# A change to a kernel

A Trainium2 kernel in Tile. Each change is traced through the code before it is run; then its result is given, and at the end why.

## The inputs

From the reference program:

~~~python
D_MODEL = 1024
BATCH = 1
SEQ = 256
DEPTH = 2
HEAD_DIM = 64
CONV_CH = 256
CONV_WIDTH = 31
DSA_HEADS = 6
MOBA_HEADS = 6
DSA_W = DSA_HEADS * HEAD_DIM
MOBA_W = MOBA_HEADS * HEAD_DIM
MIX_W = CONV_CH + DSA_W + MOBA_W
IDX_HEADS = 4
IDX_DIM = 32
DSA_TOPK = 256
DSA_Q_BLOCK = 128
MOBA_BLOCK = 256
MOBA_TOPK = 3
MOBA_Q_BLOCK = 16
ROPE_THETA = 500000.0
ROPE_FRACTION = 4
N_EXPERTS = 16
N_EXPERT_GROUPS = 4
EXPERTS_PER_GROUP = N_EXPERTS // N_EXPERT_GROUPS
TOP_K = 2
D_EXPERT = 256
EPS = 1e-6
IN_SPLITS = (CONV_CH, CONV_CH, DSA_W, HEAD_DIM, HEAD_DIM, IDX_HEADS * IDX_DIM, IDX_DIM, IDX_HEADS, MOBA_W, MOBA_W, MOBA_W)
IN_W = 2 * CONV_CH + DSA_W + 2 * HEAD_DIM + IDX_HEADS * IDX_DIM + IDX_DIM + IDX_HEADS + 3 * MOBA_W
kernel_name = 'hybrid_conv_dsa_moba_moe_block'
F32 = jnp.float32
_drawn_inputs = setup_inputs
def setup_inputs(seed: int = 0) -> dict:
    key = jax.random.key(seed)
    ks = jax.random.split(key, 18)
    def nrm(k, shape, s):
        return jax.random.normal(k, shape, F32) * s
    return {
        'x': nrm(ks[0], (BATCH, SEQ, D_MODEL), 1.0),
        'c': nrm(ks[1], (BATCH, D_MODEL), 1.0),
        'w_ada': nrm(ks[2], (DEPTH, D_MODEL, 6 * D_MODEL), 0.5 * D_MODEL ** -0.5),
        'b_ada': nrm(ks[3], (DEPTH, 6 * D_MODEL), 0.02),
        'g_mix': 1.0 + nrm(ks[4], (DEPTH, D_MODEL), 0.02),
        'w_in': nrm(ks[5], (DEPTH, D_MODEL, IN_W), D_MODEL ** -0.5),
        'w_dw': nrm(ks[6], (DEPTH, CONV_WIDTH, CONV_CH), CONV_WIDTH ** -0.5),
        'b_dw': nrm(ks[7], (DEPTH, CONV_CH), 0.02),
        'ln_conv_g': 1.0 + nrm(ks[8], (DEPTH, CONV_CH), 0.02),
        'ln_conv_b': nrm(ks[9], (DEPTH, CONV_CH), 0.02),
        'w_o': nrm(ks[10], (DEPTH, MIX_W, D_MODEL), MIX_W ** -0.5),
        'g_ffn': 1.0 + nrm(ks[11], (DEPTH, D_MODEL), 0.02),
        'w_router': nrm(ks[12], (D_MODEL, N_EXPERTS), D_MODEL ** -0.5),
        'b_router': nrm(ks[13], (N_EXPERTS,), 0.01),
        'w_gate': nrm(ks[14], (DEPTH, N_EXPERTS, D_MODEL, D_EXPERT), D_MODEL ** -0.5),
        'w_up': nrm(ks[15], (DEPTH, N_EXPERTS, D_MODEL, D_EXPERT), D_MODEL ** -0.5),
        'w_down': nrm(ks[16], (DEPTH, N_EXPERTS, D_EXPERT, D_MODEL), D_EXPERT ** -0.5),
        'g_final': 1.0 + nrm(ks[17], (D_MODEL,), 0.02),
    }
def setup_inputs(seed=0):
    import zlib
    import numpy as np
    out = dict(_drawn_inputs(seed))
    spreads = {}
    factors = {'b_dw': 2.899, 'ln_conv_g': 2.867, 'ln_conv_b': 4.159, 'g_final': 2.876}
    for name, (base, spread) in spreads.items():
        noise = np.random.default_rng([zlib.crc32(name.encode()), seed]).standard_normal(out[name].shape)
        drawn = base * np.exp(spread * noise) if base else spread * noise
        out[name] = __import__('jax').numpy.asarray(drawn.astype(out[name].dtype))
    for name, factor in factors.items():
        out[name] = (out[name] * factor).astype(out[name].dtype)
    return out
~~~

## The kernel

This version passes the check below. Parts that the changes do not touch are left out, as marked.

~~~python
import math
from contextlib import ExitStack
import concourse.bass as bass
import concourse.tile as tile
from concourse import mybir
from concourse._compat import with_exitstack
from concourse.masks import make_identity
F32 = mybir.dt.float32
F32R = mybir.dt.float32r
BF16 = mybir.dt.bfloat16
I32 = mybir.dt.int32
AF = mybir.ActivationFunctionType
OP = mybir.AluOpType
AX = mybir.AxisListType
ET = mybir.EngineType
PSUM = bass.MemoryType.PSUM
P = 128
DM = 1024
KT = DM // P
SEQ = 256
NT = SEQ // P
DEPTH = 2
HD = 64
CONV_CH = 256
CW = 31
NE = 16
FE = 256
CAP = 64
TAKE = (3, 4)
EPS = 1e-6
NEG = -1.0e30
GONE = -3.0e38
RBIG = 1024.0
TOPK = 64
QSCALE = HD ** -0.5
LSCALE = 32 ** -0.5
RING = 14
UNITS = ("sh1", "sc1", "g1", "sh2", "sc2", "g2")
BLK = 32
IXW = 292
IN_PARTS = {"cu": 0, "cg": 256, "d0": 512, "d1": 768, "q0": 1188, "q1": 1444, "m0": 1700, "m1": 1956}
@with_exitstack
def block_kernel(ctx: ExitStack, tc: tile.TileContext, x, c, w_ada, b_ada, g_mix, w_in, w_dw, b_dw, ln_conv_g,
                 ln_conv_b, w_o, g_ffn, w_router, b_router, w_gate, w_up, w_down, g_final, rope, out):
    nc = tc.nc
    V, S, G, T = nc.vector, nc.scalar, nc.gpsimd, nc.tensor
    cp = ctx.enter_context(tc.tile_pool(name="cp", bufs=1))
    ring = ctx.enter_context(tc.tile_pool(name="ring", bufs=RING))
    sm = ctx.enter_context(tc.tile_pool(name="sm", bufs=2))
    ps = ctx.enter_context(tc.tile_pool(name="ps", bufs=8, space=PSUM))
    cnt = [0]
    def bank(shape, dt=F32):
        cnt[0] += 1
        return ps.tile(shape, dt, tag="bank", name=f"bank{cnt[0]}", bufs=8)
    loads, wt, issued, freed = [], {}, [0], [0]
    def pump():
        while issued[0] < len(loads) and issued[0] - freed[0] < RING:
            key, shape, parts = loads[issued[0]]
            t = ring.tile(shape, F32, tag="w", name=f"w{issued[0]}")
            for dst, src in parts(t):
                nc.sync.dma_start(out=dst, in_=src)
            wt[key] = t
            issued[0] += 1
    def done(*keys):
        for key in keys:
            del wt[key]
            freed[0] += 1
        pump()
    def add_ada(l, *names):
        for nm in names:
            for kq in range(4):
                c0 = UNITS.index(nm) * DM
                src = w_ada[l, kq * 256:(kq + 1) * 256, c0:c0 + DM].rearrange("(k p) n -> p k n", p=P)
                loads.append((("ada", l, nm, kq), [P, 2, DM], lambda t, src=src: [(t, src)]))
    def add_win(l, *names):
        for name in names:
            if name == "ix":
                for kh in range(2):
                    rows = w_in[l, kh * 512:(kh + 1) * 512, :].rearrange("(k p) n -> p k n", p=P)
                    loads.append((("win", l, "ix", kh), [P, 4, IXW],
                                  lambda t, r=rows: [(t[:, :, 0:164], r[:, :, 1024:1188]),
                                                     (t[:, :, 164:IXW], r[:, :, 2212:2340])]))
            else:
                src = w_in[l, :, IN_PARTS[name]:IN_PARTS[name] + 256].rearrange("(k p) n -> p k n", p=P)
                loads.append((("win", l, name), [P, KT, 256], lambda t, src=src: [(t, src)]))
    def add_wo(l):
        for kp in (1, 2, 3, 0):
            src = w_o[l, kp * 256:(kp + 1) * 256, :].rearrange("(k p) n -> p k n", p=P)
            loads.append((("wo", l, kp), [P, 2, DM], lambda t, src=src: [(t, src)]))
    def moe_src(l, pr, nm, h, n=2):
        r = slice(h * (DM // n), (h + 1) * (DM // n))
        if nm == "d":
            src = w_down[l, 2 * pr:2 * pr + 2, :, r].rearrange("e (k p) n -> p e k n", p=P)
        else:
            w = w_gate if nm == "g" else w_up
            src = w[l, 2 * pr:2 * pr + 2, r, :].rearrange("e (k p) f -> p e k f", p=P)
        return [src[:, e] for e in range(2)]
    def add_moe(l):
        for pr in range(NE // 2):
            for h in range(4):
                srcs = [moe_src(l, pr, nm, h, 4) for nm in "gu"]
                loads.append((("gu", l, pr, h), [P, 2, 2, 2, FE],
                              lambda t, srcs=srcs: [(t[:, e, :, w], srcs[w][e]) for e in range(2) for w in range(2)]))
            for h in range(2):
                srcs = moe_src(l, pr, "d", h)
                loads.append((("d", l, pr, h), [P, 2, 2, 512],
                              lambda t, srcs=srcs: [(t[:, e], srcs[e]) for e in range(2)]))
    add_ada(0, "sc1", "sh1")
    for l in range(DEPTH):
        add_win(l, "ix", "cu", "cg", "d0", "d1", "q0", "q1")
# ... lines 111 to 118 left out
        if l + 1 < DEPTH:
            add_ada(l + 1, "sh1")
    ident = cp.tile([P, P], F32, name="ident")
    make_identity(nc, ident)
    causal = cp.tile([P, 3 * P], F32, name="causal")
    tri = cp.tile([P, P], BF16, name="tri")
    ones_b = cp.tile([P, P], BF16, name="ones_b")
    V.memset(ones_b, 1.0)
    mean_d = cp.tile([P, P], F32, name="mean_d")
    V.memset(mean_d, 1.0 / DM)
    mean_c = cp.tile([P, P], F32, name="mean_c")
    V.memset(mean_c, 1.0 / CONV_CH)
    iota_s = cp.tile([P, CAP], F32, name="iota_s")
    desc4 = cp.tile([P, 4], F32, name="desc4")
    low4 = cp.tile([P, 4, 4], F32, name="low4")
# ... lines 134 to 136 left out
    sel2 = cp.tile([P, 2], F32, name="sel2")
# ... lines 138 to 140 left out
    sel17 = cp.tile([P, NE + 1], F32, name="sel17")
    msel = cp.tile([P, 32], F32, name="msel")
    V.memset(msel, 0.0)
    V.memset(msel[:, NE:NE + 1], 1.0 / DM)
    eps_t = cp.tile([P, 1], F32, name="eps_t")
    V.memset(eps_t, EPS)
    xT = cp.tile([P, KT, SEQ], F32, name="xT")
    par = cp.tile([P, 60], F32, name="par")
    NR1 = DEPTH * CW * 2
    wdw = cp.tile([P, NR1], F32, name="wdw")
    bada = cp.tile([P, 96], F32, name="bada")
    ropet = cp.tile([P, NT, 48], F32, name="ropet")
    wr = cp.tile([P, KT, 32], F32, name="wr")
    brt = cp.tile([P, NE], F32, name="brt")
    cB = cp.tile([P, KT, 32], F32, name="cB")
    mod = {}
    with tc.tile_pool(name="ini", bufs=1) as ini:
        rows2 = ini.tile([60, P], F32, name="rows2")
# ... lines 159 to 166 left out
        xin = ini.tile([P, NT, DM], F32, name="xin")
        nc.scalar.dma_start(out=xin, in_=x.rearrange("b (t p) d -> p (b t) d", p=P))
        rows3 = ini.tile([96, P], F32, name="rows3")
        nc.scalar.dma_start(out=rows3, in_=b_ada.rearrange("l (k p) -> (l k) p", p=P))
        rows1 = ini.tile([NR1, P], F32, name="rows1")
# ... lines 172 to 178 left out
        for lo in (0, 2 * P):
            G.affine_select(out=causal[:, lo:lo + P], in_=causal[:, lo:lo + P], compare_op=OP.is_ge, fill=NEG,
                            base=0, pattern=[[-1, P]], channel_multiplier=1)
        trif = ini.tile([P, P], F32, name="trif")
        G.memset(trif, 1.0)
        G.affine_select(out=trif, in_=trif, compare_op=OP.is_gt, fill=0.0, base=0, pattern=[[1, P]],
                        channel_multiplier=-1)
        V.tensor_copy(tri, trif)
        G.iota(iota_s, pattern=[[1, CAP]], base=-int(RBIG), channel_multiplier=0,
               allow_small_or_imprecise_dtypes=True)
        G.iota(desc4, pattern=[[-1, 4]], base=4, channel_multiplier=0, allow_small_or_imprecise_dtypes=True)
        V.tensor_add(sel17, ident[:, 0:17], ident[:, 32:49])
        V.tensor_add(sel17, sel17, ident[:, 64:81])
        V.tensor_add(sel17, sel17, ident[:, 96:113])
        V.tensor_scalar(brt, brt, 0.5, None, OP.add)
        pst = bank([P, 384])
        T.transpose(pst[:, 0:60], rows2, ident[:60, :60])
        V.tensor_copy(par, pst[:, 0:60])
        cT = par[:, 44:52]
        cth = sm.tile([P, KT], F32, name="cth")
        S.activation(cth, cT, AF.Tanh, scale=0.5)
        ca = sm.tile([P, KT], F32, name="ca")
        V.scalar_tensor_tensor(out=ca, in0=cth, scalar=1.0, in1=cT, op0=OP.add, op1=OP.mult)
        V.tensor_scalar(cB, ca[:, :, None].to_broadcast([P, KT, 32]), 0.5, None, OP.mult)
        for kp in range(KT // 2):
            pt = bank([P, 2, SEQ])
            for i in range(2):
                for t in range(NT):
                    T.transpose(pt[:, i, t * P:(t + 1) * P], xin[:, t, (2 * kp + i) * P:(2 * kp + i + 1) * P], ident)
            V.tensor_copy(xT[:, 2 * kp:2 * kp + 2, :], pt)
        pst = bank([P, 384])
        T.transpose(pst[:, 128:128 + 96], rows3, ident[:96, :96])
        T.transpose(pst[:, 256:256 + NR1], rows1, ident[:NR1, :NR1])
        V.tensor_copy(bada, pst[:, 128:128 + 96])
        V.tensor_copy(wdw, pst[:, 256:256 + NR1])
    def warm(func, src):
        t = sm.tile([P, 1], F32, name="warm", tag="warm", bufs=2)
        S.activation(t, src[:, 0:1], func, bias=eps_t, scale=0.0)
    class Ada:
        def __init__(self, l, nm):
            self.l, self.nm, self.pa, self.kq = l, nm, None, 0
        def part(self):
# ... lines 221 to 223 left out
            W = wt["ada", self.l, self.nm, kq]
# ... lines 225 to 231 left out
            if self.kq == 4:
                self.ev = sm.tile([P, 512], F32, name="adaev", tag="adaev", bufs=1)
                S.copy(self.ev, self.pa)
        def finish(self):
            l, nm = self.l, self.nm
            pc = bank([P, 4, 2])
            for b in range(4):
                T.matmul(pc[:, b, :], self.ev[:, b * P:(b + 1) * P], sel2, start=True, stop=True)
            t = sm.tile([P, KT], F32, name=f"{nm}_{l}", tag=nm)
            o = 48 * l + 8 * UNITS.index(nm)
            V.tensor_tensor(t.rearrange("p (h b) -> p h b", h=2), pc.rearrange("p b h -> p h b"),
                            bada[:, o:o + 8].rearrange("p (h b) -> p h b", h=2), OP.add)
            if nm in ("sc1", "sc2"):
                gcol = (0 if nm == "sc1" else 16) + 8 * l
                V.scalar_tensor_tensor(out=t, in0=t, scalar=1.0, in1=par[:, gcol:gcol + 8], op0=OP.add, op1=OP.mult)
            mod[nm, l] = t
    class Fill:
        def __init__(self, *units):
            self.steps = []
            for i, (l, nm) in enumerate(units):
                a = Ada(l, nm)
                s = [a.part] * 4
                if i > 0:
                    s.insert(2, prev.finish)
                self.steps += s
                prev = a
            self.steps.append(prev.finish)
        def take(self, n=100):
            while n > 0 and self.steps:
                step = self.steps.pop(0)
                step()
                n -= 1
    class Norm:
        def __init__(self, *tiles):
            self.pn = None
            self.tiles = (lambda: sm.tile([P, SEQ], F32, name="sq", tag="sq", bufs=2), *tiles)
        def add(self, k):
            if self.pn is None:
                self.pn, self.n = bank([P, NT]), 0
            sq = self.tiles[k % len(self.tiles)]()
            S.activation(sq, xT[:, k, :], AF.Square)
            for t in range(NT):
                T.matmul(self.pn[:, t:t + 1], sq[:, t * P:(t + 1) * P], mean_d[:, 0:1],
                         start=(self.n == 0 and t == 0), stop=(self.n == KT - 1 and t == NT - 1),
                         skip_group_check=True)
            self.n += 1
        def rstd(self):
            std = sm.tile([P, NT], F32, name="nstd", tag="std")
            S.activation(std, self.pn, AF.Sqrt, bias=eps_t)
            V.reciprocal(std, std)
            rd = sm.tile([P, NT, P], F32, name="rd", tag="rs", bufs=1)
            for t in range(NT):
                V.tensor_scalar(rd[:, t, :], ident, std[:, t:t + 1], float(DM), OP.mult, OP.mult)
            self.rs = bank([P, SEQ])
            T.matmul(self.rs, mean_d, rd.rearrange("p t n -> p (t n)"), start=True, stop=True)
    class Router:
        def __init__(self, wk, l):
            self.wk = wk
            a2, sh2 = mod["sc2", l], mod["sh2", l]
            self.w = sm.tile([P, KT, 32], F32, name="wrp", tag="wrp", bufs=1)
            V.tensor_tensor(self.w, wr, a2[:, :, None].to_broadcast([P, KT, 32]), OP.mult)
            tb = sm.tile([P, 512], F32, name="tlb", tag="adaev", bufs=1)[:, 0:KT * NE]
            tb = tb.rearrange("p (k e) -> p k e", e=NE)
            V.tensor_tensor(tb, wr[:, :, 0:NE], sh2[:, :, None].to_broadcast([P, KT, NE]), OP.mult)
            self.tl = sm.tile([P, NE], F32, name="tls", tag="tls", bufs=1)
            V.tensor_reduce(self.tl, tb.rearrange("p k e -> p e k"), AX.X, OP.add)
            self.pr = None
        def bias(self):
            pl = bank([P, NE])
            T.matmul(pl, mean_d, self.tl, start=True, stop=True)
            self.lb = sm.tile([P, NE], F32, name="lb", tag="lb", bufs=1)
            S.activation(self.lb, pl, AF.Copy, scale=float(DM))
        def add(self, k):
            if self.pr is None:
                self.pr = bank([P, SEQ])
            if k == KT - 1:
                sq = sm.tile([P, SEQ], F32, name="sq", tag="sq", bufs=2)
            elif k % 2:
                sq = self.wk.tile([P, 2, SEQ], F32, name="sq", tag="t2k", bufs=3)[:, 0, :]
            else:
                sq = self.wk.tile([P, 3 * P], F32, name="sq", tag="sx", bufs=4)[:, 0:SEQ]
            S.activation(sq, xT[:, k, :], AF.Square)
            j = 32 * (k % 4)
            T.matmul(self.pr[j:j + 32, :], self.w[:, k, :], xT[:, k, :], start=(k < 4), stop=False)
            T.matmul(self.pr[j:j + 32, :], msel, sq, start=False, stop=(k >= 4))
    def residual(pa, k, g, norm):
        V.scalar_tensor_tensor(out=xT[:, k, :], in0=pa, scalar=g[:, k:k + 1], in1=xT[:, k, :], op0=OP.mult, op1=OP.add)
        norm.add(k)
    def split(wk, w, shape):
        WH = wk.tile(shape, F32R, name="WH", tag="WH", bufs=4)
        WL = wk.tile(shape, F32R, name="WL", tag="WL", bufs=4)
        S.copy(WH, w)
        G.tensor_tensor(WL, w, WH.bitcast(F32), OP.subtract)
        return WH, WL
    def mixers(big, wk, l, norm):
        a1, sh1 = mod["sc1", l], mod["sh1", l]
        rs = norm.rs
        hH = big.tile([P, KT, SEQ], F32R, name="hH", tag="H")
        hL = big.tile([P, KT, SEQ], F32R, name="hL", tag="L")
        for k in range(KT):
            t = wk.tile([P, SEQ], F32, name="ht", tag="ht")
            V.scalar_tensor_tensor(out=t, in0=xT[:, k, :], scalar=a1[:, k:k + 1], in1=rs, op0=OP.mult, op1=OP.mult)
            S.activation(hH[:, k, :], t, AF.Identity, bias=sh1[:, k:k + 1])
            V.scalar_tensor_tensor(out=hL[:, k, :], in0=t, scalar=sh1[:, k:k + 1], in1=hH[:, k, :].bitcast(F32),
                                   op0=OP.add, op1=OP.subtract)
        QK = big.tile([P, 10, SEQ], F32, name="QK")
        VV = big.tile([P, NT, 7 * HD], F32, name="VV")
        def w_rows(name, k):
            if name == "ix":
                return wt["win", l, "ix", k // 4][:, k % 4:k % 4 + 2, :]
            return wt["win", l, name][:, k:k + 2, :]
        def proj(name, w=256):
# ... lines 344 to 349 left out
            for kh in range(4):
                WH, WL = split(wk, w_rows(name, 2 * kh), [P, 2, w])
                for kk in range(2):
                    k = 2 * kh + kk
                    for t in range(NT):
                        tt = slice(t * P, (t + 1) * P)
                        first = k == 0 and (w > 256 or t == 0)
                        last = k == KT - 1 and (w > 256 or t == NT - 1)
                        T.matmul(pts[t], hH[:, k, tt], WH[:, kk, :], start=first, stop=False)
                        T.matmul(pts[t], hH[:, k, tt], WL[:, kk, :], start=False, stop=False)
                        T.matmul(pts[t], hL[:, k, tt], WH[:, kk, :], start=False, stop=last)
                if name == "ix" and kh % 2 == 1:
                    done(("win", l, "ix", kh // 2))
            if name != "ix":
                done(("win", l, name))
            return pp
        def proj_T(name):
            pp = bank([P, 2, SEQ])
            for kh in range(4):
                WH, WL = split(wk, w_rows(name, 2 * kh), [P, 2, 256])
                for kk in range(2):
                    k = 2 * kh + kk
                    for cc in range(2):
                        cs = slice(cc * P, (cc + 1) * P)
                        T.matmul(pp[:, cc, :], WH[:, kk, cs], hH[:, k, :], start=(k == 0 and cc == 0), stop=False)
                        T.matmul(pp[:, cc, :], WH[:, kk, cs], hL[:, k, :], start=False, stop=False)
                        T.matmul(pp[:, cc, :], WL[:, kk, cs], hH[:, k, :], start=False, stop=(k == KT - 1 and cc == 1))
            done(("win", l, name))
            return pp
        def rope_in_place(buf, c0, nh, dh, half, o):
# ... lines 380 to 384 left out
            ta = wk.tile(shp, F32, name="ropa", tag="ropa", bufs=1)
            tb = wk.tile(shp, F32, name="ropb", tag="ropb", bufs=1)
# ... lines 387 to 391 left out
        def transposes(dst, srcs):
            pt = bank([P, 2, SEQ])
            for i, s in enumerate(srcs):
                for t in range(NT):
                    T.transpose(pt[:, i, t * P:(t + 1) * P], s[:, t, :], ident)
            V.tensor_copy(dst, pt[:, 0:len(srcs), :])
        def t2k(shape, name):
            return wk.tile(shape, F32, name=name, tag="t2k", bufs=3)
        SEG = ((0, P), (P, 3 * P))
        def score_mm(pairs):
            for dst, q, k in pairs:
                T.matmul(dst[:, 0:P], q[:, 0:P], k[:, 0:P], start=True, stop=True)
            for dst, q, k in pairs:
                T.matmul(dst[:, P:3 * P], q[:, P:2 * P], k[:, 0:2 * P], start=True, stop=True)
        def select_keys(iw):
            acc = big.tile([P, 3 * P], F32, name="isc")
            pls = [bank([P, 3 * P]) for _ in range(4)]
            score_mm([(pls[h], QK[32 * h:32 * h + 32, 4, :], QK[32 * h:32 * h + 32, 5, :]) for h in range(4)])
            for h in range(4):
                rl = wk.tile([P, 3 * P], F32, name="rl", tag="sx", bufs=4)
# ... lines 412 to 416 left out
            m8 = sm.tile([P, NT, 8], F32, name="m8", tag="m8")
# ... lines 418 to 425 left out
        class Pair:
            def __init__(self, q, k, va, vb, mask, dst):
                self.a = (q, k, va, vb, mask, dst)
            def score(self):
                q, k, _, _, mask, _ = self.a
                scs = [bank([P, 3 * P]) for _ in range(2)]
                score_mm([(scs[i], q[64 * i:64 * i + 64], k[64 * i:64 * i + 64]) for i in range(2)])
                nm = sm.tile([P, 4], F32, name="nm", tag="nm")
                sums = sm.tile([P, 4], F32, name="sums", tag="sums")
                self.prs = []
                for i in range(2):
                    pr = wk.tile([P, 3 * P], F32, name="pr", tag="sx", bufs=4)
                    for t, (lo, hi) in enumerate(SEG):
                        u = 2 * i + t
                        V.tensor_tensor_reduce(out=pr[:, lo:hi], in0=scs[i][:, lo:hi], in1=mask[:, lo:hi],
                                               scale=-QSCALE, scalar=3.0e38, op0=OP.add, op1=OP.min,
                                               accum_out=nm[:, u:u + 1])
                        S.activation(pr[:, lo:hi], pr[:, lo:hi], AF.Exp, bias=nm[:, u:u + 1], scale=-1.0,
                                     accum_out=sums[:, u:u + 1])
                    self.prs.append(pr)
                V.reciprocal(sums, sums)
                for i in range(2):
                    for t, (lo, hi) in enumerate(SEG):
                        u = 2 * i + t
                        V.tensor_scalar(self.prs[i][:, lo:hi], self.prs[i][:, lo:hi], sums[:, u:u + 1], None, OP.mult)
            def flip(self):
                self.pts = []
                for i in range(2):
                    ptp = bank([P, 3 * P])
                    for b in range(3):
                        T.transpose(ptp[:, b * P:(b + 1) * P], self.prs[i][:, b * P:(b + 1) * P], ident)
                    pT = wk.tile([P, 3 * P], F32, name="pT", tag="pT")
                    if i == 0:
                        S.copy(pT, ptp)
                    else:
                        V.tensor_copy(pT, ptp)
                    self.pts.append(pT)
            def value(self):
                _, _, va, vb, _, dst = self.a
                po = bank([P, SEQ])
                for i, v in enumerate((va, vb)):
                    T.matmul(po[64 * i:64 * i + 64, :], v[0], self.pts[i][:, 0:2 * P], start=True, stop=False)
                for i, v in enumerate((va, vb)):
                    T.matmul(po[64 * i:64 * i + 64, P:2 * P], v[1], self.pts[i][:, 2 * P:3 * P], start=False,
                             stop=True)
                S.copy(yH[:, dst, :], po)
                V.tensor_tensor(yL[:, dst, :], po, yH[:, dst, :].bitcast(F32), OP.subtract)
        def heads(name, nrope, tail=None):
            pp = proj(name)
            pb = t2k([P, NT, 256], "pb")
            if tail is None:
                S.copy(pb, pp)
            else:
                S.copy(pb[:, :, 0:64 * nrope], pp[:, :, 0:64 * nrope])
                S.copy(tail, pp[:, :, 64 * nrope:256])
            rope_in_place(pb, 0, nrope, HD, 8, 0)
            return pb
        def flip2(dst, pb):
            transposes(dst, [pb[:, :, 0:128], pb[:, :, 128:256]])
# ... lines 485 to 490 left out
        ik4 = wk.tile([P, NT, P], F32, name="ik4", tag="kdup", bufs=1)
        V.tensor_copy(ik4.rearrange("p t (r d) -> p t r d", r=4),
                      pi[:, :, None, 128:160].to_broadcast([P, NT, 4, 32]))
        iw = sm.tile([P, NT, 4], F32, name="iw", tag="iw")
# ... lines 495 to 500 left out
        S.activation(sg, pg, AF.Tanh, scale=0.5)
        ca_ = big.tile([P, 2, CW - 1 + SEQ], F32, name="cva")
        V.memset(ca_[:, :, 0:CW - 1], 0.0)
        V.scalar_tensor_tensor(out=ca_[:, :, CW - 1:], in0=sg, scalar=1.0, in1=pu, op0=OP.add, op1=OP.mult)
        vd = [VV[:, t, 0:HD] for t in range(NT)]
        dsa = [Pair(QK[:, i, :], QK[:, 3, :], vd, vd, sel, 2 + i) for i in range(3)]
        blk = []
        for i in range(3):
# ... lines 509 to 513 left out
        kd = wk.tile([P, NT, P], F32, name="kd", tag="kdup", bufs=1)
        V.tensor_copy(kd.rearrange("p t (r d) -> p t r d", r=2), p1[:, :, None, 128:192].to_broadcast([P, NT, 2, HD]))
        p2 = heads("q0", 4)
        flip2(QK[:, 0:2, :], p0)
        p3 = heads("q1", 4)
        transposes(QK[:, 2:4, :], [p1[:, :, 0:128], kd])
        early = Fill((l, "g1"), (l, "sh2"))
        early.take(9)
        flip2(QK[:, 6:8, :], p2)
        dsa[0].score()
        p4 = heads("m0", 4)
        early.take()
        flip2(QK[:, 8:10, :], p3)
        dsa[1].score()
        dsa[0].flip()
        pp = proj("m1")
        yH = big.tile([P, KT, SEQ], F32R, name="yH", tag="H")
        yL = big.tile([P, KT, SEQ], F32R, name="yL", tag="L")
        S.copy(VV[:, :, HD:HD + 256], pp)
        dsa[0].value()
        flip2(QK[:, 4:6, :], p4)
        dsa[1].flip()
        dsa[2].score()
        early = Fill((l, "sc2"))
        early.take(3)
        dsa[1].value()
        early.take(1)
        blk[0].score()
        dsa[2].flip()
        early.take()
        router = Router(wk, l)
        dsa[2].value()
        pos = [bank([P, 2, SEQ]) for _ in range(KT // 2)]
        nk = [0]
        def out_part(k):
            ki = nk[0]
            for n in range(KT):
                if n % 4 == 0:
                    WH, WL = split(wk, wt["wo", l, k // 2][:, k % 2, n * P:(n + 4) * P], [P, 512])
                ns = slice((n % 4) * P, (n % 4 + 1) * P)
                po = pos[n // 2][:, n % 2, :]
                T.matmul(po, WH[:, ns], yH[:, k, :], start=(ki == 0 and n % 2 == 0), stop=False)
                T.matmul(po, WH[:, ns], yL[:, k, :], start=False, stop=False)
                T.matmul(po, WL[:, ns], yH[:, k, :], start=False, stop=(ki == KT - 1 and n % 2 == 1))
            nk[0] += 1
            if k % 2 == 1:
                done(("wo", l, k // 2))
        cy = big.tile([P, 2, SEQ], F32, name="cvy")
        hw = wk.tile([P, 2 * CW], F32, name="hw", tag="hw", bufs=1)
        V.tensor_scalar(hw, wdw[:, l * 2 * CW:(l + 1) * 2 * CW], 0.5, None, OP.mult)
        for cc in range(2):
            bcol = par[:, 32 + 2 * l + cc:33 + 2 * l + cc]
            for tp in range(CW):
                w = hw[:, 2 * tp + cc:2 * tp + cc + 1]
                src = ca_[:, cc, tp:tp + SEQ]
                if tp == 0:
# ... lines 570 to 573 left out
        out_part(2)
        blk[0].flip()
        blk[1].score()
        pm = bank([P, SEQ])
# ... lines 578 to 582 left out
        S.activation(cs, yc, AF.Square)
        router.bias()
        out_part(3)
        blk[0].value()
        blk[1].flip()
        blk[2].score()
        pv = bank([P, SEQ])
        for cc in range(2):
            T.matmul(pv, mean_c, cs[:, cc, :], start=(cc == 0), stop=(cc == 1))
        rsd = wk.tile([P, SEQ], F32, name="rsd", tag="ht")
        S.activation(rsd, pv, AF.Sqrt, bias=eps_t)
        V.reciprocal(rsd, rsd)
        V.tensor_tensor(yc, yc, rsd[:, None, :].to_broadcast([P, 2, SEQ]), OP.mult)
        for cc in range(2):
# ... lines 597 to 599 left out
        S.activation(th, yc, AF.Tanh, scale=0.5)
        V.scalar_tensor_tensor(out=yc, in0=th, scalar=1.0, in1=yc, op0=OP.add, op1=OP.mult)
        S.activation(yH[:, 0:2, :], yc, AF.Copy, scale=0.5)
        V.scalar_tensor_tensor(out=yL[:, 0:2, :], in0=yc, scalar=0.5, in1=yH[:, 0:2, :].bitcast(F32), op0=OP.mult,
                               op1=OP.subtract)
        out_part(4)
        blk[1].value()
        blk[2].flip()
        out_part(5)
        blk[2].value()
# ... lines 610 to 612 left out
        out_part(1)
        warm(AF.Sqrt, th[:, 0, :])
        nxt = Fill((l, "g2"), *(((l + 1, "sc1"),) if l + 1 < DEPTH else ()))
        nxt.take(1)
        for n in range(KT):
            residual(pos[n // 2][:, n % 2, :], n, mod["g1", l], router)
        return router, nxt
    def route(wk, router, xtp, gH, gL, fill):
        def tmp(shape, nm):
            return wk.tile(shape, F32, name=nm, tag=nm, bufs=1)
        part = wk.tile([P, SEQ], F32, name="part", tag="eth", bufs=1)
        V.tensor_copy(part, router.pr)
        fill(0)
        pl = bank([P, NT, NE + 1])
        for t in range(NT):
            T.matmul(pl[:, t, :], part[:, t * P:(t + 1) * P], sel17, start=True, stop=True)
        std = sm.tile([P, NT], F32, name="std", tag="std")
        S.activation(std, pl[:, :, NE], AF.Sqrt, bias=eps_t)
        warm(AF.Tanh, std)
        fill(1)
        rst = sm.tile([P, NT], F32, name="rst", tag="rst")
        V.reciprocal(rst, std)
        lg = tmp([P, NT, NE], "lg")
        for t in range(NT):
# ... lines 637 to 639 left out
        S.activation(aff, lg, AF.Tanh, scale=0.5)
        bi = tmp([P, NT, NE], "bi")
        V.scalar_tensor_tensor(out=bi, in0=aff, scalar=0.5, in1=brt[:, None, :].to_broadcast([P, NT, NE]), op0=OP.mult,
                               op1=OP.add)
# ... lines 644 to 667 left out
        gtr, eql = (wk.tile([P, FE], F32, name=n, tag="eac")[:, 0:8 * 16].rearrange("p (g a b) -> p g a b", g=8, a=4)
# ... lines 669 to 676 left out
        slb = wk.tile([P, NT, NE], BF16, name="slb", tag="slb", bufs=1)
        V.scalar_tensor_tensor(out=slb.rearrange("p t (g e) -> p (t g) e", e=4), in0=ct, scalar=1.5, in1=ingb,
                               op0=OP.is_lt, op1=OP.mult)
        sl = tmp([P, 8, 4], "sl")
        V.scalar_tensor_tensor(out=sl, in0=ct, scalar=1.5, in1=ingb, op0=OP.is_lt, op1=OP.mult)
        fill(2)
        for h in range(2):
            for t in range(NT):
                hs = slice(h * 512, (h + 1) * 512)
                xs = wk.tile([P, 512], F32, name="xs", tag="yf")
# ... lines 687 to 690 left out
        pk = bank([P, NT + 1, NE])
        T.matmul(pk[:, 0, :], tri, slb[:, 0, :], start=True, stop=True)
        T.matmul(pk[:, 1, :], ones_b, slb[:, 0, :], start=True, stop=False)
        T.matmul(pk[:, 1, :], tri, slb[:, 1, :], start=False, stop=True)
        T.matmul(pk[:, 2, :], ones_b, slb[:, 0, :], start=True, stop=False)
        T.matmul(pk[:, 2, :], ones_b, slb[:, 1, :], start=False, stop=True)
        npair = NE // 2
        cnt2 = pk[:, 2, :].rearrange("p (q b) -> p q b", b=2)
        f = tmp([P, npair], "f")
        V.tensor_scalar(f, cnt2[:, :, 0], BLK + 0.5, None, OP.is_lt)
        fi = wk.tile([1, npair], I32, name="fi", tag="fi", bufs=1)
        V.tensor_copy(fi, f[0:1, :])
        fill(3)
        _, fr = nc.values_load_multi_w_load_instructions(fi[0:1, :], engines=(ET.PE,), min_val=0, max_val=1)
        rk = tmp([P, NT, NE], "rk")
        V.scalar_tensor_tensor(out=rk, in0=slf, scalar=-RBIG, in1=pk[:, 0:NT, :], op0=OP.mult, op1=OP.add)
        rk2 = rk.rearrange("p t (q b) -> p t q b", b=2)
        ky = tmp([P, NT, npair, 4], "ky")
        a32 = tmp([P, NT, npair], "a32")
        fb = f[:, None, :].to_broadcast([P, NT, npair])
        V.tensor_scalar(a32, rk2[:, :, :, 0], float(-BLK), None, OP.add)
        dl = tmp([P, NT, npair], "dl")
        V.scalar_tensor_tensor(out=dl, in0=rk2[:, :, :, 1], scalar=float(-2 * BLK), in1=a32, op0=OP.add,
                               op1=OP.subtract)
        V.tensor_tensor(dl, dl, fb, OP.mult)
        V.tensor_tensor(ky[:, :, :, 0], dl, a32, OP.add)
        V.tensor_copy(ky[:, :, :, 1:3], rk2)
        V.tensor_scalar(ky[:, :, :, 3], rk2[:, :, :, 1], float(-BLK), None, OP.add)
        def gates():
            V.tensor_scalar(aff, aff, 0.5, 0.5, OP.mult, OP.add)
# ... lines 721 to 723 left out
            V.tensor_reduce(gsum[:, :, 0], gt, AX.X, OP.add)
            V.reciprocal(gsum, gsum)
            V.tensor_tensor(gt, gt, gsum.to_broadcast([P, NT, NE]), OP.mult)
            gt2 = gt.rearrange("p t (q b) -> p t q b", b=2)
            gy = tmp([P, NT, npair, 4], "gy")
            V.tensor_copy(gy[:, :, :, 1:3], gt2)
            V.tensor_copy(gy[:, :, :, 3], gt2[:, :, :, 1])
            nf = tmp([P, npair], "nf")
            V.tensor_scalar(nf, f, -1.0, 1.0, OP.mult, OP.add)
            V.tensor_tensor(dl, gt2[:, :, :, 1], fb, OP.mult)
            V.tensor_tensor(a32, gt2[:, :, :, 0], nf[:, None, :].to_broadcast([P, NT, npair]), OP.mult)
            V.tensor_tensor(gy[:, :, :, 0], dl, a32, OP.add)
            return gt, gy
        def flags():
            fl = wk.tile([1, 3 * npair + 1], I32, name="flags", tag="flags", bufs=1)
            nb = tmp([P, npair], "nb")
            V.tensor_scalar(nb, f, float(-BLK), None, OP.mult)
            mx = tmp([1, npair], "mx")
            V.tensor_tensor(mx, cnt2[0:1, :, 1], nb[0:1, :], OP.add)
            V.tensor_tensor(mx, mx, cnt2[0:1, :, 0], OP.max)
            for ch in range(3):
                V.tensor_scalar(fl[:, ch * npair + 1:(ch + 1) * npair + 1], mx, CAP * (ch + 1) + 0.5, None, OP.is_gt)
            m1x = tmp([1, 1], "m1x")
            V.tensor_reduce(m1x, mx, AX.X, OP.max)
# ... lines 748 to 750 left out
    def moe(big, wk, l, router, nxt, nnorm):
        a2, sh2 = mod["sc2", l], mod["sh2", l]
        npair = NE // 2
        last = l + 1 == DEPTH
        if last:
            xtok = big.tile([P, NT, DM], F32, name="xtok", tag="X8", bufs=2)
        gH = big.tile([P, NT, DM], F32R, name="gH")
        gL = big.tile([P, NT, DM], F32R, name="gL")
        xtp = {}
        def fill(i):
            if i > 1:
                nxt.take(TAKE[i - 2])
                return
            for t in range(NT):
                pt = bank([P, 512])
                for j in range(4):
                    T.transpose(pt[:, j * P:(j + 1) * P], xT[:, 4 * i + j, t * P:(t + 1) * P], ident)
                if last:
                    V.tensor_copy(xtok[:, t, i * 512:(i + 1) * 512], pt)
                xtp[i, t] = pt
        ky, gates, flags_, rk, fr = route(wk, router, xtp, gH, gL, fill)
        kyf = ky.rearrange("p t q b -> p t (q b)")
        def onehot(key, D, nb, w):
            V.tensor_tensor(D.rearrange("p t (b s) -> p t b s", s=w),
                            iota_s[:, None, None, 0:w].to_broadcast([P, NT, nb, w]),
                            key[:, :, :, None].to_broadcast([P, NT, nb, w]), OP.is_equal)
        def weigh(g, D, GD, nb, w):
            V.tensor_tensor(GD.rearrange("p t (b s) -> p t b s", s=w),
                            D.bitcast(F32).rearrange("p t (b s) -> p t b s", s=w),
                            g[:, :, :, None].to_broadcast([P, NT, nb, w]), OP.mult)
        def onehot_T(GD, np_, DT, gate):
            pt = bank([P, np_, SEQ])
            for pr in range(np_):
                for t in range(NT):
                    T.transpose(pt[:, pr, t * P:(t + 1) * P], GD[:, t, pr * P:(pr + 1) * P], ident)
            V.tensor_scalar(DT, pt, 0.0, None, OP.is_gt)
            V.tensor_reduce(gate, pt, AX.X, OP.add)
        def gather(XT, D, n, kps):
            for kp in kps:
# ... lines 790 to 796 left out
                for i in range(2):
                    k = 2 * kp + i
                    if kp % 2 == 0:
                        S.activation(XT[:, k, :], pg[:, i, :], AF.Identity, bias=sh2[:, k:k + 1], scale=a2[:, k:k + 1])
                    else:
                        V.tensor_scalar(XT[:, k, :], pg[:, i, :], a2[:, k:k + 1], sh2[:, k:k + 1], OP.mult, OP.add)
        def silu_mul(pgu, th, ac):
            S.activation(th, pgu[:, 0, :], AF.Tanh, scale=0.5)
            V.scalar_tensor_tensor(out=ac, in0=th, scalar=1.0, in1=pgu[:, 0, :], op0=OP.add, op1=OP.mult)
            V.scalar_tensor_tensor(out=ac, in0=ac, scalar=0.5, in1=pgu[:, 1, :], op0=OP.mult, op1=OP.mult)
        def blocks(pr):
            return ((0, BLK, bass.ds(fr[pr], 1)), (BLK, BLK, 0), (2 * BLK, 2 * BLK, 1))
        def expert_up(pr, XT, o, th, ac):
            pgu = bank([P, 2, FE])
            pf = pgu.rearrange("p w f -> p (w f)")
            for k in range(KT):
                W = wt["gu", l, pr, k // 2].rearrange("p e k w f -> p e k (w f)")
                for b0, n, e in blocks(pr):
                    T.matmul(pf[b0:b0 + n, :], XT[:, k, o + b0:o + b0 + n], W[:, e, k % 2, :],
                             start=(k == 0), stop=(k == KT - 1))
                if k % 2 == 1:
                    done(("gu", l, pr, k // 2))
            silu_mul(pgu, th, ac)
        def act_T(ac, aT):
            pt = bank([P, 2, P])
            for f in range(2):
                T.transpose(pt[:, f, :], ac[:, f * P:(f + 1) * P], ident)
            V.tensor_copy(aT, pt)
        def put_down(pd, gate, h, Yh, Yl):
# ... lines 826 to 828 left out
            elif last:
                yf = wk.tile([P, 512], F32, name="yf", tag="yf")
# ... lines 831 to 837 left out
        def expert_down(pr, gate, aT, Yh, Yl):
            for h in range(2):
                W = wt["d", l, pr, h]
                pd = bank([P, 512])
                for f in range(2):
                    for b0, n, e in blocks(pr):
                        T.matmul(pd[b0:b0 + n, :], aT[:, f, b0:b0 + n], W[:, e, f, :], start=(f == 0), stop=(f == 1))
                done(("d", l, pr, h))
                put_down(pd, gate, h, Yh, Yl)
        accs = []
        def combine(DT, Yh, Yl, first=False):
            if last:
                for h in range(2):
                    for t in range(NT):
                        if Yl is None:
                            T.matmul(accs[2 * t + h], DT.bitcast(F32)[:, t * P:(t + 1) * P],
                                     Yh[:, h * 512:(h + 1) * 512], start=False, stop=False, skip_group_check=True)
                            continue
                        for z in (Yh, Yl):
                            T.matmul(accs[2 * t + h], DT[:, t * P:(t + 1) * P], z[:, h * 512:(h + 1) * 512],
                                     start=False, stop=False, skip_group_check=True)
                return
            if first:
                accs.extend(bank([P, 2, SEQ]) for _ in range(KT // 2))
            for k in range(KT):
                for zi, z in enumerate((Yh, Yl)):
                    T.matmul(accs[k // 2][:, k % 2, :], z[:, k * P:(k + 1) * P], DT,
                             start=(first and zi == 0 and k % 2 == 0), stop=(zi == 1), skip_group_check=True)
        def act_tiles():
            return (wk.tile([P, FE], F32, name="eth", tag="eth", bufs=1), wk.tile([P, FE], F32, name="eac", tag="eac"))
        def out_tiles(whole=False):
            aT = wk.tile([P, 2, P], F32, name="eaT", tag="eaT", bufs=1)
            if whole:
                return aT, wk.tile([P, DM], F32, name="Yf", tag="Yh"), None
            return aT, wk.tile([P, DM], F32R, name="Yh", tag="Yh"), wk.tile([P, DM], F32R, name="Yl", tag="Yl")
        engs = (ET.PE, ET.Activation, ET.DVE, ET.Pool)
        def extra(pr, ch, tiles):
            x8, oD, oGD, oDT, rc, ogate, th, ac, aT, Yh, Yl = tiles
            oXT, wbuf = x8[:, 0:KT // 2, :].rearrange("p a (b n) -> p (a b) n", b=2), x8[:, KT // 2:, :]
            def fetch(nm, h):
                v = wbuf.rearrange("p (e a) n -> p e a n", e=2)
                for e, src in enumerate(moe_src(l, pr, nm, h, 4)):
                    nc.gpsimd.dma_start(out=v[:, e], in_=src)
                return v
            V.tensor_scalar(rc[:, :, 0], rk[:, :, 2 * pr], float(-CAP * (ch + 1)), None, OP.add)
            V.tensor_scalar(rc[:, :, 1], rk[:, :, 2 * pr + 1], nb[:, pr:pr + 1], float(-CAP * (ch + 1)), OP.add, OP.add)
            onehot(rc, oD, 2, CAP)
            weigh(gt[:, :, 2 * pr:2 * pr + 2], oD, oGD, 2, CAP)
# ... lines 886 to 888 left out
            for w, nm in enumerate("gu"):
                for k in range(KT):
                    if k % 2 == 0:
                        W = fetch(nm, k // 2)
# ... lines 893 to 897 left out
            for h in range(2):
                pd = bank([P, 512])
                for c in range(2):
                    W = fetch("d", 2 * h + c)
# ... lines 902 to 909 left out
        def if_over(pr, ch, tiles):
            o = ch * npair + 1 + pr
            _, more = nc.values_load_multi_w_load_instructions(fl[0:1, o:o + 1], engines=engs, min_val=0, max_val=1)
            with tc.If(more[0]):
                extra(pr, ch, tiles)
        quads = [{} for _ in range(npair // 2)]
        def prep1(q):
            d = quads[q]
            d["D"] = wk.tile([P, NT, 2 * P], F32R, name="D", tag="D")
            onehot(kyf[:, :, 8 * q:8 * q + 8], d["D"], 8, BLK)
        def prep2(q):
            d = quads[q]
            d["GD"] = wk.tile([P, NT, 2 * P], F32, name="GD", tag="GD", bufs=1)
            weigh(gyf[:, :, 8 * q:8 * q + 8], d["D"], d["GD"], 8, BLK)
        def prep3(q):
            d = quads[q]
            d["DT"] = wk.tile([P, 2, SEQ], F32R, name="DT", tag="DT")
            d["gate"] = sm.tile([P, 2], F32, name="gate", tag="gate")
            onehot_T(d["GD"], 2, d["DT"], d["gate"])
        def prep4(q, kps):
            d = quads[q]
            if "XT" not in d:
                d["XT"] = big.tile([P, KT, 2 * P], F32, name="XT", tag="X8", bufs=2)
            gather(d["XT"], d["D"], 2 * P, kps)
# ... lines 934 to 940 left out
        if last:
            dg = wk.tile([P, KT, P], F32, name="dg", tag="Yh")
            g2b = big.tile([P, DM], F32, name="g2b")
            V.tensor_tensor(dg, ident[:, None, :].to_broadcast([P, KT, P]),
                            mod["g2", l][:, :, None].to_broadcast([P, KT, P]), OP.mult)
            for h in range(2):
                pb = bank([P, 512])
                T.matmul(pb, mean_d, dg[:, 4 * h:4 * h + 4, :], start=True, stop=True)
                S.activation(g2b[:, h * 512:(h + 1) * 512], pb, AF.Copy, scale=float(DM))
        prev = None
        for pr in range(npair):
            q = pr // 2
            more = q + 1 < npair // 2
            if last and pr == npair - 1:
                o = big.tile([P, NT, DM], F32, name="o", tag="X8", bufs=2)
                gfb = wk.tile([P, DM], F32, name="gfb", tag="Yl")
                nc.sync.dma_start(out=gfb, in_=bass.AP(tensor=g_final.tensor, offset=g_final.offset,
                                                       ap=[[0, P], [1, DM]]))
            XT, DT, gate = quads[q]["XT"], quads[q]["DT"], quads[q]["gate"]
            th, ac = act_tiles()
            expert_up(pr, XT, (pr % 2) * P, th, ac)
            if pr % 2 == 0 and more:
                prep1(q + 1)
                prep2(q + 1)
            if prev is not None:
                combine(*prev, pr == 1)
            else:
                nxt.take()
            if prev is None and last:
                accs.extend(bank([P, 512]) for _ in range(4))
                for t in range(NT):
                    for h in range(2):
                        T.matmul(accs[2 * t + h], ident, xtok[:, t, h * 512:(h + 1) * 512], start=True, stop=False,
                                 skip_group_check=True)
            aT, Yh, Yl = out_tiles(last and pr == npair - 1)
            act_T(ac, aT)
            if more:
                if pr % 2 == 0:
                    prep3(q + 1)
                prep4(q + 1, range(2 * (pr % 2), 2 * (pr % 2) + 2))
            expert_down(pr, gate[:, pr % 2:pr % 2 + 1], aT, Yh, Yl)
            prev = (DT[:, pr % 2, :], Yh, Yl)
        _, anyov = nc.values_load_multi_w_load_instructions(fl[0:1, 0:1], engines=engs, min_val=0, max_val=1)
        rc = sm.tile([P, NT, 2], F32, name="rc", tag="rc", bufs=1)
        G.memset(rc, 0.0)
        tiles = (big.tile([P, KT, 2 * P], F32, name="ox8", tag="X8", bufs=2),
                 wk.tile([P, NT, 2 * P], F32R, name="oD", tag="D")[:, :, 0:P],
                 wk.tile([P, NT, 2 * P], F32, name="oGD", tag="GD", bufs=1)[:, :, 0:P],
                 wk.tile([P, 2, SEQ], F32R, name="oDT", tag="DT")[:, 0:1, :],
                 rc,
                 sm.tile([P, 1], F32, name="ogate", tag="ogate", bufs=1), *act_tiles(), *out_tiles())
        with tc.If(anyov[0]):
            for p2 in range(npair):
                if_over(p2, 0, tiles)
        combine(*prev)
        warm(AF.Sqrt, rc[:, 0, :])
        if last:
            return accs, gfb, o
        fill = Fill((l + 1, "sh1"))
        fill.take(3)
        for k in range(KT):
            residual(accs[k // 2][:, k % 2, :], k, mod["g2", l], nnorm)
        fill.take(1)
        nnorm.rstd()
        fill.take()
    def finish(wk, accs, gfb, o):
        ss = sm.tile([P, NT, 2], F32, name="ss")
        for h in range(2):
            for t in range(NT):
                hs = slice(h * 512, (h + 1) * 512)
                sq = wk.tile([P, 512], F32, name="fsq", tag="yf")
                S.activation(sq, accs[2 * t + h], AF.Square, accum_out=ss[:, t, h:h + 1])
                V.tensor_tensor(o[:, t, hs], accs[2 * t + h], gfb[:, hs], OP.mult)
        rst = sm.tile([P, NT], F32, name="rst", tag="rst")
        V.tensor_tensor(rst, ss[:, :, 0], ss[:, :, 1], OP.add)
        S.activation(rst, rst, AF.Sqrt, bias=eps_t, scale=1.0 / DM)
        V.reciprocal(rst, rst)
        for t in range(NT):
            for h in range(2):
                hs = slice(h * 512, (h + 1) * 512)
                if h == 0:
                    V.tensor_scalar(o[:, t, hs], o[:, t, hs], rst[:, t:t + 1], None, OP.mult)
                else:
                    S.activation(o[:, t, hs], o[:, t, hs], AF.Copy, scale=rst[:, t:t + 1])
                (nc.sync, nc.scalar)[h].dma_start(out=out[0, t * P:(t + 1) * P, hs], in_=o[:, t, hs])
    norm = Norm()
    with tc.manual_schedule(engines={ET.PE}):
        for k in range(KT):
            norm.add(k)
        fill = Fill((0, "sc1"), (0, "sh1"))
        fill.take(2)
        norm.rstd()
        fill.take()
    for l in range(DEPTH):
        with tc.tile_pool(name=f"mb{l}", bufs=1) as big, tc.tile_pool(name=f"mw{l}", bufs=2) as wk:
            with tc.manual_schedule(engines={ET.PE}):
                router, nxt = mixers(big, wk, l, norm)
        with tc.tile_pool(name=f"eb{l}", bufs=1) as big, tc.tile_pool(name=f"ew{l}", bufs=2) as wk:
            norm = Norm(lambda: wk.tile([P, 512], F32, name="sqy", tag="yf")[:, 0:SEQ])
# ... lines 1040 to 1043 left out
_INS = ['x', 'c', 'w_ada', 'b_ada', 'g_mix', 'w_in', 'w_dw', 'b_dw', 'ln_conv_g', 'ln_conv_b', 'w_o', 'g_ffn',
        'w_router', 'b_router', 'w_gate', 'w_up', 'w_down', 'g_final']
def _rope_tables():
    import numpy as np
    parts = []
    for half in (8, 4):
        inv = np.exp(np.float32(-math.log(500000.0)) * (np.arange(half, dtype=np.float32) * np.float32(2.0)
                                                        / np.float32(2 * half))).astype(np.float32)
        ang = np.arange(SEQ, dtype=np.float32)[:, None] * inv[None, :]
        cos, sin = np.cos(ang).astype(np.float32), np.sin(ang).astype(np.float32)
        parts += [cos, cos, -sin, sin]
    tab = np.concatenate(parts, axis=1)
    return np.ascontiguousarray(tab.reshape(NT, P, -1).transpose(1, 0, 2))
def kernel(**inputs):
# ... lines 1058 to 1062 left out
    for name in _INS:
        a = np.ascontiguousarray(inputs[name])
        arrays[f"in_{name}"] = a
        args.append(nc.dram_tensor(f"in_{name}", a.shape, mybir.dt.from_np(a.dtype), kind="ExternalInput").ap())
    tab = _rope_tables()
    arrays["in_rope"] = tab
    args.append(nc.dram_tensor("in_rope", tab.shape, F32, kind="ExternalInput").ap())
    out = nc.dram_tensor("out_0", (1, SEQ, DM), F32, kind="ExternalOutput").ap()
# ... lines 1071 to 1075 left out
~~~

## The check

Each version is built for the chip and then run in the instruction-level simulator with its race detector on. The run must end, and the outputs must be finite and agree with the reference within bounds. A version can fail by a data race, a semaphore race, a deadlock, NaN or inf, wrong values, a read of memory that it has not written, or a refusal by the build. The simulator fills memory that was never written with NaN and refuses most reads of bytes that still belong to an earlier tile. Tile gives a tile its slot at its first write; tiles of one tag take their slots in the order in which the code first writes them, while other ready work may be reordered; a deadlock over slots is found when the kernel is built.

## Change 1, to the kernel above

~~~diff
--- before.py
+++ after.py
@@ -267,23 +267,15 @@
             self.tiles = (lambda: sm.tile([P, SEQ], F32, name="sq", tag="sq", bufs=2), *tiles)
         def add(self, k):
             if self.pn is None:
-                self.pn, self.n = bank([P, NT]), 0
+                self.pn, self.n = bank([P, SEQ]), 0
             sq = self.tiles[k % len(self.tiles)]()
             S.activation(sq, xT[:, k, :], AF.Square)
-            for t in range(NT):
-                T.matmul(self.pn[:, t:t + 1], sq[:, t * P:(t + 1) * P], mean_d[:, 0:1],
-                         start=(self.n == 0 and t == 0), stop=(self.n == KT - 1 and t == NT - 1),
-                         skip_group_check=True)
+            T.matmul(self.pn, mean_d, sq, start=(self.n == 0), stop=(self.n == KT - 1))
             self.n += 1
         def rstd(self):
-            std = sm.tile([P, NT], F32, name="nstd", tag="std")
-            S.activation(std, self.pn, AF.Sqrt, bias=eps_t)
-            V.reciprocal(std, std)
-            rd = sm.tile([P, NT, P], F32, name="rd", tag="rs", bufs=1)
-            for t in range(NT):
-                V.tensor_scalar(rd[:, t, :], ident, std[:, t:t + 1], float(DM), OP.mult, OP.mult)
-            self.rs = bank([P, SEQ])
-            T.matmul(self.rs, mean_d, rd.rearrange("p t n -> p (t n)"), start=True, stop=True)
+            self.rs = sm.tile([P, SEQ], F32, name="rs", tag="rs", bufs=1)
+            S.activation(self.rs, self.pn, AF.Sqrt, bias=eps_t)
+            V.reciprocal(self.rs, self.rs)
     class Router:
         def __init__(self, wk, l):
             self.wk = wk
@@ -538,8 +530,8 @@
         early.take(3)
         dsa[1].value()
         early.take(1)
+        dsa[2].flip()
         blk[0].score()
-        dsa[2].flip()
         early.take()
         router = Router(wk, l)
         dsa[2].value()
@@ -992,15 +984,18 @@
         with tc.If(anyov[0]):
             for p2 in range(npair):
                 if_over(p2, 0, tiles)
+        if not last:
+            fill = Fill((l + 1, "sh1"))
+            fill.take(1)
         combine(*prev)
         warm(AF.Sqrt, rc[:, 0, :])
         if last:
             return accs, gfb, o
-        fill = Fill((l + 1, "sh1"))
-        fill.take(3)
+        fill.take(2)
         for k in range(KT):
             residual(accs[k // 2][:, k % 2, :], k, mod["g2", l], nnorm)
-        fill.take(1)
+            if k == 3:
+                fill.take(1)
         nnorm.rstd()
         fill.take()
     def finish(wk, accs, gfb, o):
~~~

### Trace

1. The hunks in order, with no judgement yet.
 - `Norm.add`: `self.pn` goes from `bank([P, NT])` to `bank([P, SEQ])`. Two one-column matmuls with `sq` stationary become one with `mean_d` stationary and `sq` moving. `skip_group_check` goes.
 - `Norm.rstd`: `nstd` (tag `std`), `rd` (tag `rs`) and the PSUM result go. `self.rs` becomes an `sm` tile `[P, SEQ]`, tag `rs`, bufs=1.
 - `mixers`: `dsa[2].flip()` moves ahead of `blk[0].score()`. Tags `sx` and `pT` and the banks are touched.
 - `moe` tail: `Fill((l + 1, "sh1"))` is built under `if not last`, and one step is taken before `combine(*prev)`. Two follow it, one comes at `k == 3` of the residual loop, and the finish still comes after `rstd`.

2. Arithmetic of the new `add`. `T.matmul(self.pn, mean_d, sq, ...)` computes `mean_d.T @ sq`. `mean_d` is [128,128] filled with 1/1024 and `sq` is [128,256], so the output is [128,256]. Each row m holds the sum over p of sq[p, n]/1024. Over k = 0..7 that adds 1024 features, so `pn[m, n]` is the mean square of token n on every partition. The old form put token t*128+m on partition m and spread it later through `rd`. The new layout is already [feature partition, token].

3. Flags by hand. At k=0, `self.n == 0` gives start=True, stop=False, which clears the bank's bits and overwrites 256 columns on four quadrants. At k=3 both are False and the bits are set, so it adds. At k=7 stop is True. One output region is named by all eight, so the Trainium skill's PSUM rule (first matmul with the flag, the rest without) is met exactly. Size is 256 × 4 = 1024 bytes, inside one 2 KiB bank. The removed `skip_group_check` belonged to two column groups sharing one start; there is now one ordinary group.

4. `rstd`. `S.activation(self.rs, self.pn, AF.Sqrt, bias=eps_t)` reads PSUM and writes SBUF, which ScalarE may do. It yields sqrt(mean + EPS) for every token. `V.reciprocal(self.rs, self.rs)` is a same-shape in-place SBUF operation. The old chain scaled by `float(DM)` and multiplied by 1/DM through `mean_d`, a net factor of 1. The new chain needs no factor, so values agree apart from rounding.

5. Who reads `rs`? In `mixers`, `rs = norm.rs` feeds `V.scalar_tensor_tensor(out=t, in0=xT[:, k, :], scalar=a1[:, k:k + 1], in1=rs, ...)`. Every operand is now SBUF at partition 0, so no quadrant mismatch arises. The shape is [128,256] on both inputs.
 Can layer 1's `rs` overwrite layer 0's too early with bufs=1? The last printed read of layer 0's tile is the `hH`/`hL` loop of `mixers(0)`. The next write is `nnorm.rstd()` at the end of `moe(0)`, traced later and depending on `xT` updates from `mixers(0)` and `moe(0)`. The slot is free without a cycle. Its size equals old `rd`: 2 × 128 × 4 = 1024 bytes, the same as 256 × 4, so the space does not grow.

6. Squares. At top level `tiles` holds only the `sm` lambda, bufs=2. In `moe` it alternates `sq` and `sqy[:, 0:SEQ]` of tag `yf`. Each is written in full over 256 columns, then read once by PE. At top level, trip k=2 waits for the k=0 matmul, which sits ahead on PE. No operand is partly unwritten.

7. The `mixers` swap, slots of `sx` (4). Before the swapped lines `dsa[0].flip()` and `dsa[1].flip()` have consumed their `pr` tiles, and `dsa[2].score()` holds two. In the new order `dsa[2].flip()` reads these two, then `blk[0].score()` takes two more. At most 4 are wanted, and less pressure arises than before.
 Slots of `pT` (default bufs=2): does `dsa[2].flip()` find two? `dsa[1].flip()` took both, and `dsa[1].value()` is printed above `early.take(1)`, hence above the flip. Its matmuls on PE precede the new transposes in the manual order, so the copies into `pT` wait only on earlier PE work.
 `dsa[2].value()` still follows `dsa[2].flip()`, so `self.pts` exists. The next `pT` user, `blk[0].flip()`, comes after it.

8. Banks around that swap. Standing: the `pa` of `Fill((l, "sc2"))`, drained by `S.copy(self.ev, self.pa)` after its fourth part. The flip wants two, each freed by a copy into `pT`. `score` wants two, each freed by the `tensor_tensor_reduce`. Those copies need `prs`, produced by VectorE and ScalarE from `dsa[2].score()`, earlier on PE. So PE may stall, but each awaited instruction depends only on earlier PE work. `pos` then takes four banks after `dsa[2].value()`, in the same place as before.

9. The `moe` tail. Does the name `fill` clash? `def fill(i)` is handed to `route` earlier and is already rebound in the same function by the passing code. The new binding comes after `route` returned. When `last` is True no object is built and `return accs, gfb, o` comes before `fill.take(2)`, so no wrong call is reached.

10. Does `wt["ada", 1, "sh1", 0]` exist at the earlier `take(1)`? The load list ends layer 0 with `add_ada(l + 1, "sh1")`; the lines just before it are left out. All `gu` and `d` keys of `moe(0)` are done after pr=7, inside `expert_up` and `expert_down`. `combine` frees none, and `If` blocks fetch through `nc.gpsimd.dma_start` in `extra`. The set of freed keys is therefore identical at the old and new positions, and the key is present equally. The body of `part` is partly left out; its use of `cB` and `pa` cannot be read in full.

11. Step counts: 4 parts and a finish make 5. The new order is 1, 2, 1 (at k=3), then the remaining finish. Before `finish`, `self.kq == 4` has triggered the copy to `ev`, because the fourth part ran at k=3. `adaev` with bufs=1 was last used by `nxt` and by the router's `tb`, both finished earlier. `mod["sh1", 1]` is set before `mixers(1)` reads it.

12. Banks at the tail. `accs` hold 4, `pa` 1 and `pn` 1 from residual k=0, which is 6. `combine(*prev)` with pr=7 passes `first=False`, so it allocates none. `finish` takes `pc`, after which at most 7 are used even if `pn` lingers. The old code also took one for `rs`. The early part sits after the closed `If`, so `pa` is not held through `extra`.
 Do interleaved open groups harm each other? `pa`, the four `accs` and `pn` are separate live tiles, each padded to its own bank. A start flag clears bits only in its own bank, so the part at k=3 leaves `pn`'s partial sum intact, and k=4 adds properly.

13. Reordering against data: `residual` at k=3 writes `xT[:, 3, :]`, then the square reads it. The part touches `cB` and a ring tile only, as far as printed, with nothing in common. ScalarE's extra copy between squares creates no cycle, since `pa` depends on loads and PE work already ahead.

14. Weighing. The riskiest new access is the read of `rs` by `mixers` in its changed memory. It is closed by `T.matmul(self.pn, mean_d, sq, ...)` filling all 128 rows and 256 columns, and by the reciprocal before the read. Second is the earlier `pT` demand, closed by `dsa[1].value()` above it. What remains is rounding that could move a close top-k choice, and the unseen body of `part`. The forecast is a pass.

Verdict before the run: it passes the check (chance of passing: 89 in 100).

### Result

The version passed the check.

## Why change 1 passed

A near version deadlocked:

~~~text
DeadlockException: Deadlock detected!
Tile rc_10202 (needed by I-10203, InstMemset from kernel.py::980) is waiting for a slot of tag 'rc' (without tag= or offset=, a tile's tag is its name) of pool 'sm' (bufs=1); all of that tag's slots are held by rc_3222.
Tile bank143_3253 (needed by I-3234, BassTileConditionalBlock from kernel.py::987) is waiting for a slot of tag 'bank' of pool 'ps' (bufs=8); only 5 of that tag's slots are held (by bank100_2460, bank101_2461, bank102_2462, bank140_3180, bank99_2459), but this control-flow block can't start until as many are free as its body uses.
[cut]
~~~

From that version to this one:

~~~diff
--- before.py
+++ after.py
@@ -971,7 +971,4 @@
                     prep3(q + 1)
                 prep4(q + 1, range(2 * (pr % 2), 2 * (pr % 2) + 2))
-            if not last and pr == npair - 1:
-                fill = Fill((l + 1, "sh1"))
-                fill.take(1)
             expert_down(pr, gate[:, pr % 2:pr % 2 + 1], aT, Yh, Yl)
             prev = (DT[:, pr % 2, :], Yh, Yl)
@@ -989,4 +986,5 @@
                 if_over(p2, 0, tiles)
         if not last:
+            fill = Fill((l + 1, "sh1"))
             fill.take(1)
         combine(*prev)
@@ -994,5 +992,5 @@
         if last:
             return accs, gfb, o
-        fill.take(1)
+        fill.take(2)
         for k in range(KT):
             residual(accs[k // 2][:, k % 2, :], k, mod["g2", l], nnorm)
~~~

The place most easily broken is the overflow `If` at the tail of `moe`. The message points to the rule: a control-flow block cannot start until enough slots of a tag are free for what its body uses. At that point the four `accs` banks are still held: `combine(*prev)` adds to them after the block, and the `residual` loop reads them after that. In this version `fill.take(1)` comes after the `with tc.If(anyov[0])` block, so the `pa` of the `sh1` unit is not yet held, and 8 − 4 = 4 banks are free.

The near version took that first part before `expert_down` at `pr == npair - 1`. Its three later parts stood after the `If`, so `pa` could not drain to `self.ev` before it. The message lists five held: bank99 to bank102, which fit the four `accs`, and bank140, likely `pa`, since two `pd` banks fall between it and bank143 of the block. Three free banks were too few, so the body needs at least four; this build shows that four suffice. The `rc` line follows from this: rc_3222 cannot be released while the block never starts.

On a chip. No chip run of this version is shown, and a pass in the simulator leaves that open.

The trace in hindsight. Step 12 decided it: "The early part sits after the closed `If`, so `pa` is not held through `extra`." It gave the right line, but it did not state that the banks the block waits for must be free together, nor count 4 free against 3.

Step 13 is false in "touches `cB` and a ring tile only, as far as printed". The printed lines of `part` also read `self.pa` and write `self.ev` at the fourth part, which is the one run at k=3, and `cB` is in none of them. Its conclusion of no clash with `xT` rests on left-out lines of `part`, as does step 10 in part.

The pass settles the doubts about rounding in top-k and about the unseen body of `part`, for the checked inputs.

To carry over. When a change moves work that opens a PSUM bank past a Tile `If`, count the banks still held where the block starts, because the block waits together for the free banks that it needs; here three free banks were too few and four sufficed.
